# A change to a kernel

A Trainium2 kernel in raw Bass. Each change is traced through the code before it is run; then its result is given, and at the end why.

## The inputs

From the reference program:

~~~python
D_MODEL = 2048
BATCH = 1
SEQ = 256
DEPTH = 2
DIFF_HEADS = 8
DIFF_QK_DIM = 64
DIFF_V_DIM = 128
DIFF_WIDTH = DIFF_HEADS * DIFF_V_DIM
MLA_HEADS = 8
MLA_Q_RANK = 512
MLA_KV_RANK = 512
MLA_NOPE_DIM = 128
MLA_ROPE_DIM = 64
MLA_V_DIM = 128
MLA_WIDTH = MLA_HEADS * MLA_V_DIM
MIX_WIDTH = DIFF_WIDTH + MLA_WIDTH
IN_SIZES = (
    DIFF_HEADS * 2 * DIFF_QK_DIM,
    DIFF_HEADS * 2 * DIFF_QK_DIM,
    DIFF_WIDTH,
    DIFF_WIDTH,
    MLA_Q_RANK,
    MLA_KV_RANK,
    MLA_ROPE_DIM,
    MLA_WIDTH,
)
IN_WIDTH = sum(IN_SIZES)
ROPE_THETA = 10000.0
NUM_BUCKETS = 32
MAX_DISTANCE = 128
BLOCK_Q = 128
EPS = 1e-6
NEG_INF = -1e30
DEPTH_2 = 1
SSM_HEAD_DIM = 64
SSM_HEADS = D_MODEL // SSM_HEAD_DIM
D_SSM = SSM_HEADS * SSM_HEAD_DIM
SSM_GROUPS = 8
HEADS_PER_GROUP = SSM_HEADS // SSM_GROUPS
D_STATE = 128
CONV_WIDTH = 4
SSD_CHUNK = 128
D_XBC = D_SSM + 2 * SSM_GROUPS * D_STATE
ATT_HEAD_DIM = 128
ATT_HEADS = D_MODEL // ATT_HEAD_DIM
D_ATT = ATT_HEADS * ATT_HEAD_DIM
def setup_inputs(seed=0):
    out = dict(first_inputs(seed))
    for name, value in second_inputs(seed + 1).items():
        if name != "x":
            out[name + "_2"] = value
    return out
def setup_inputs(seed=0):
    import zlib
    import numpy as np
    out = dict(_drawn_inputs(seed))
    spreads = {}
    factors = {'diff_subln_g': 5.012, 'mla_q_norm_g': 8.0, 'mla_kv_norm_g': 8.0, 'conv_b_2': 5.491}
    for name, (base, spread) in spreads.items():
        noise = np.random.default_rng([zlib.crc32(name.encode()), seed]).standard_normal(out[name].shape)
        drawn = base * np.exp(spread * noise) if base else spread * noise
        out[name] = __import__('jax').numpy.asarray(drawn.astype(out[name].dtype))
    for name, factor in factors.items():
        out[name] = (out[name] * factor).astype(out[name].dtype)
    return out
~~~

## The kernel

This version passes the check below. Parts that the changes do not touch are left out, as marked.

~~~python
import math
from contextlib import ExitStack, contextmanager
import concourse.bass as bass
from concourse import mybir
F32 = mybir.dt.float32
F32R = mybir.dt.float32r
ALU = mybir.AluOpType
ACT = mybir.ActivationFunctionType
ET = mybir.EngineType
AX = mybir.AxisListType
P = 128
D = 2048
S = 256
T = S // P
DEPTH = 2
UNIT = 512
KC = 2
CHUNK = KC * UNIT
RING = 4
KT = D // P
UC = KT // KC
# ... lines 22 to 24 left out
DH, DQK, DV = 8, 64, 128
MH, NOPE, ROPE, MV = 8, 128, 64, 128
QR = KVR = 512
W_IN = 6208
SH, SG, HPG, SN = 32, 8, 4, 128
HD = 64
# ... lines 31 to 40 left out
B_PRE, B_MLP, B_SSM, B_CW, B_CB, B_DTB, B_AL, B_DS = 0, 16, 32, 48, 176, 208, 240, 272
B_N = 304
class Mark:
    def __init__(self, sem, n, frames):
        self.sem, self.n, self.frames = sem, n, frames
class Marks:
    def __init__(self, nc, plan):
        self.nc, self.plan, self.stack = nc, plan, []
        self.count, self.named = {}, {}
        self.eng = {"pe": nc.tensor, "act": nc.scalar, "dve": nc.vector, "pool": nc.gpsimd,
                    "sp": nc.sync}
        self.handle = {}
    def add(self, name, handle, start=0):
        self.handle[name], self.count[name] = handle, start
    def stride(self, frame, sem):
        return self.plan.get((frame, sem), 0)
    @contextmanager
    def loop(self, name, n, carry=()):
        for eng, names in carry:
            for m in names:
                if m in self.named:
                    self.wait(eng, self.named[m])
        start = dict(self.count)
        with self.nc.Fori(0, n, engines=(ET.PE, ET.Activation, ET.DVE, ET.Pool)) as i:
            frame = {"name": name, "var": i, "n": n, "live": True, "marks": {}}
            self.stack.append(frame)
            yield i
            self.stack.pop()
            frame["live"] = False
        for s in self.count:
            self.plan[(name, s)] = self.count[s] - start[s]
            self.count[s] = start[s] + n * (self.count[s] - start[s])
        for k, m in frame["marks"].items():
            self.plan[(name, "last", k)] = (m.sem, m.n)
    def done(self, ins, sem, name=None, by=1):
        ins.then_inc(self.handle[sem], by)
        self.count[sem] += by
        return self.keep(name, Mark(sem, self.count[sem], list(self.stack)))
    def keep(self, name, m):
        if name:
            self.named[name] = m
            for f in self.stack:
                f["marks"][name] = m
        return m
    def value(self, sem, n, frames, back=None):
        v = n
        for f in frames:
            st = self.stride(f["name"], sem)
            if f["live"]:
                k = f["var"]
                v = v + (k * st if st else 0)
                if f is back:
                    assert not self.plan.get("real") or n - st > 0, (sem, n, st)
# ... lines 94 to 97 left out
    def wait_value(self, eng, sem, v, alone=True):
        self.eng[eng].wait_ge(self.handle[sem], v)
        if alone and not isinstance(v, int):
            self.eng[eng].sem_inc(self.handle["holder_" + eng])
    def wait(self, eng, m):
        if m is not None:
            self.wait_value(eng, m.sem, self.value(m.sem, m.n, m.frames))
    def wait_last(self, eng, name):
# ... lines 106 to 110 left out
        last = self.plan.get((f["name"], "last", name))
        if last is None:
            return self.wait(eng, self.named.get(name))
        sem, n = last
        self.wait_value(eng, sem, self.value(sem, n, list(self.stack), back=f))
def build(nc, plan, x, layer_c, w_in, w_uq, w_ukv, w_out, rel_table, block_c, rows_c, w_in_2,
          w_out_2, w_up, w_down, c_ident, c_tri, c_mask, c_bucket, c_rope, out):
    with ExitStack() as ctx:
        def sb(name, shape, dt=F32):
            return ctx.enter_context(nc.sbuf_tensor(name, shape, dt))
        def sem(name):
            return ctx.enter_context(nc.semaphore(name))
        M = Marks(nc, plan)
        pe, act, dve, pool, sp = nc.tensor, nc.scalar, nc.vector, nc.gpsimd, nc.sync
        wait, done, last, keep = M.wait, M.done, M.wait_last, M.keep
        raw = sb("raw", [P, RING, CHUNK])
        w_hi = sb("w_hi", [P, RING, CHUNK], F32R)
        w_lo = sb("w_lo", [P, RING, CHUNK], F32R)
        a_hi = sb("a_hi", [P, KT, S], F32R)
        a_lo = sb("a_lo", [P, KT, S], F32R)
        b_hi = sb("b_hi", [P, 2 * GT, S], F32R)
        b_lo = sb("b_lo", [P, 2 * GT, S], F32R)
        xres = sb("xres", [P, T, D])
        ident = sb("ident", [P, P])
# ... lines 135 to 139 left out
        bc = sb("bc", [P, B_N])
        ARENA = 21 * 1024
        arena = sb("arena", [P, ARENA])
        stat = sb("stat", [P, 128])
        def cut(at, *shape):
            n = 1
            for v in shape:
                n *= v
            assert at + n <= ARENA, (at, n)
            ap = arena[:, at:at + n]
            if len(shape) == 2:
                return ap.rearrange("p (a b) -> p a b", b=shape[1])
            if len(shape) == 3:
                return ap.rearrange("p (a b c) -> p a b c", b=shape[1], c=shape[2])
            return ap
        pg = ctx.enter_context(nc.psum_tensor("pg", [P, 2, 2, 512], F32))
        pa = ctx.enter_context(nc.psum_tensor("pa", [P, 4, 512], F32))
        bias_dram = nc.dram_tensor("bias_scratch", (P, DH, 512), F32, kind="Internal").ap()
        for e in ("pe", "act", "dve", "pool"):
            M.add(e, sem(f"progress_{e}"), CREDIT)
            M.eng[e].sem_inc(M.handle[e], CREDIT)
        for e in ("pe", "act", "dve", "pool", "sp"):
            M.handle["holder_" + e] = sem(f"holder_{e}")
        landed = [sem(f"landed{s}") for s in range(RING)]
        M.add("rounded", sem("rounded"))
        M.add("split", sem("split"), RING)
        dve.sem_inc(M.handle["split"], RING)
        M.add("used", sem("used"))
        M.count["unit"] = 0
        M.add("out_a", sem("out_a"), 2)
        M.add("out_v", sem("out_v"), 2)
        act.sem_inc(M.handle["out_a"], 2)
# ... lines 172 to 177 stand in the diff
        def stream():
            c = [0]
            def load(src, n, k, base):
                s = c[0] % RING
                num = base + c[0]
                M.wait_value("sp", "split", num + 1)
                dst = raw[:, s, 0:k * n].rearrange("p (k n) -> p k n", k=k)
                sp.dma_start(dst, src.rearrange("(k p) n -> p k n", p=P)).then_inc(landed[s], 32)
# ... lines 186 to 194 left out
            with sp.Fori(0, DEPTH) as l:
# ... lines 196 to 205 left out
                def low_rank(w, c0, cn, h0, hn):
                    for j in range(2):
                        s = c[0] % RING
                        M.wait_value("sp", "split", lb + c[0] + 1)
                        for k in range(KC):
                            dst = raw[:, s, k * UNIT:(k + 1) * UNIT].rearrange("p (h c) -> p h c", h=hn)
                            r0 = (j * KC + k) * P
                            sp.dma_start(dst, w[r0:r0 + P, h0:h0 + hn, c0:c0 + cn]).then_inc(
# ... lines 214 to 255 left out
            for j in range(RING):
                s = (c[0] + j) % RING
                M.wait_value("sp", "split", c[0] + j + 1)
                sp.dma_start(raw[:, s, :].rearrange("p (k n) -> p k n", k=KC),
                             w_down[0:KC * P, 0:UNIT].rearrange("(k p) n -> p k n", p=P)).then_inc(
# ... lines 261 to 264 left out
        def split_next():
            s = M.count["rounded"] % RING
            M.count[f"landed{s}"] += 32
            M.wait_value("act", f"landed{s}", here(f"landed{s}"), alone=False)
            if chunk_no[0]:
                M.wait_value("act", "used", here("used"), alone=False)
            done(act.copy(w_hi[:, s, :], raw[:, s, :]), "rounded")
            M.wait_value("dve", "rounded", here("rounded"), alone=False)
# ... lines 273 to 275 left out
        def host(steps):
            hosted["at"], hosted["steps"] = 0, steps
            for f in steps.get(-1, ()):
                f()
        def multiply(emit):
            s = M.count["used"] % RING
            M.wait_value("pe", "split", here("used") + RING + 1, alone=False)
# ... lines 283 to 288 left out
        def column_chunk(s, k0, par, first, final, a0):
            ins = None
            for kk in range(KC):
                for f in range(4):
                    wh = w_hi[:, s, kk * UNIT + f * P:kk * UNIT + (f + 1) * P]
                    wl = w_lo[:, s, kk * UNIT + f * P:kk * UNIT + (f + 1) * P]
                    o = pg[:, par, f // 2, (f % 2) * S:(f % 2 + 1) * S]
                    ah, al = a_hi[:, a0 + k0 + kk, :], a_lo[:, a0 + k0 + kk, :]
                    for n, (l, r) in enumerate(((wh, ah), (wh, al), (wl, ah))):
                        ins = pe.matmul(o, l, r, start=(first and kk == 0 and f % 2 == 0 and n == 0),
# ... lines 299 to 304 stand in the diff
                wh, wl = w_hi[:, s, kk * n:(kk + 1) * n], w_lo[:, s, kk * n:(kk + 1) * n]
                for t in range(T):
                    ah = (act_hi or a_hi)[:, a0 + k0 + kk, t * P:(t + 1) * P]
                    al = (act_lo or a_lo)[:, a0 + k0 + kk, t * P:(t + 1) * P]
                    for m, (l, r) in enumerate(((ah, wh), (ah, wl), (al, wh))):
                        ins = pe.matmul(pg[:, par, t, 0:n], l, r,
                                        start=(first and kk == 0 and m == 0),
                                        stop=(final and kk == kc - 1 and m == 2))
            return ins
        def unit(kind, evac, chunks=UC, a0=0, n=UNIT, kc=KC, hi=None, lo=None, after=None):
            par = M.count["unit"] % 2
            M.wait_value("pe", "out_a", here("unit") + 1)
            M.wait_value("pe", "out_v", here("unit") + 1)
            for j in range(chunks):
# ... lines 319 to 324 stand in the diff
                multiply(emit)
            M.count["unit"] += 1
            complete = Mark("used", M.count["used"], list(M.stack))
            wait("act", complete)
            wait("dve", complete)
            a, v = evac(par)
            done(v, "out_v")
            done(a or after(), "out_a")
# ... lines 333 to 341 left out
        def fence(engines=("pe", "act", "dve", "pool"), on=("pe", "act", "dve", "pool"), gemm=True):
            for e in engines:
                for o in on + (("used", "out_a", "out_v") if gemm else ()):
                    M.wait_value(e, o, here(o))
        def rstd(ss, dst, width):
            n = ss.shape[1]
            m = done(dve.tensor_scalar(ss, ss, 1.0 / width, EPS, ALU.mult, ALU.add), "dve")
            wait("pool", m)
            return done(pool.tensor_tensor(dst, ss, cvals[:, 1:2].to_broadcast([P, n]), ALU.pow), "pool")
        def transposer(src, a0, gain=None, diag=None, banks=(0, 1, 2, 3), free=None):
            def turn(kp):
                b = banks[kp % len(banks)]
                last("pe", f"bank{b}")
                for kk in range(2):
                    for t in range(T):
                        k = 2 * kp + kk
                        o = pa[:, b, kk * S + t * P:kk * S + (t + 1) * P]
                        if diag is None:
                            ins = pe.transpose(o, src(t)[:, k * P:(k + 1) * P], ident[:, :])
                        else:
                            ins = pe.matmul(o, src(t)[:, k * P:(k + 1) * P], diag(t), start=True,
                                            stop=True)
                m = done(ins, "pe")
                wait("act", m)
                wait("dve", m)
                if free:
                    free(kp)
                if gain is None:
                    dst_h = a_hi[:, a0 + 2 * kp:a0 + 2 * kp + 2, :]
                    dst_l = a_lo[:, a0 + 2 * kp:a0 + 2 * kp + 2, :]
                    ps = pa[:, b, :].rearrange("p (k s) -> p k s", k=2)
                    h = done(act.copy(dst_h, ps), "act")
                    wait("dve", h)
                    return done(dve.tensor_tensor(dst_l, ps, dst_h.bitcast(F32), ALU.subtract), "dve",
                                f"bank{b}")
                for kk in range(2):
                    k = 2 * kp + kk
                    h = done(act.activation(a_hi[:, a0 + k, :], pa[:, b, kk * S:(kk + 1) * S], ACT.Copy,
                                            scale=gain[:, k:k + 1]), "act")
                wait("dve", h)
                for kk in range(2):
                    k = 2 * kp + kk
                    m = done(dve.scalar_tensor_tensor(a_lo[:, a0 + k, :], pa[:, b, kk * S:(kk + 1) * S],
                                                      gain[:, k:k + 1], a_hi[:, a0 + k, :].bitcast(F32),
                                                      ALU.mult, ALU.subtract), "dve", f"bank{b}")
                return m
            return turn
        def feed(turn, n, ahead=3):
            marks = {}
            def bring(kp):
                marks[kp] = turn(kp)
            steps = {k: [] for k in range(-1, n)}
            for kp in range(n):
                steps[max(kp - ahead, -1)].append(lambda kp=kp: bring(kp))
            for kp in range(n):
                steps[kp - 1].append(lambda kp=kp: wait("pe", marks[kp]))
            return steps
        def square_sums(srcs, tmps, ss):
            for i, (src, tmp) in enumerate(zip(srcs, tmps)):
                if i % 2 == 0:
                    a = done(act.activation(tmp, src, ACT.Square, accum_out=ss[:, i:i + 1]), "act")
                else:
# ... lines 404 to 423 stand in the diff
                last("pool", "scored")
                last("pool", "maxed")
                box["staged"] = stage()
            def score_step():
# ... lines 428 to 441 left out
                for mm in range(maps):
                    for i, (a, b, _) in enumerate(ROWS):
                        k = 2 * mm + i
                        m = done(act.activation(sc[e][:, mm, a:b], sc[e][:, mm, a:b], ACT.Exp,
                                                bias=neg[:, k:k + 1], accum_out=den[:, k:k + 1]), "act")
# ... lines 447 to 449 left out
            def turn_step():
                wait("pe", box["weighed"])
                last("pe", "pt_copied")
                for b in range(3):
                    ins = pe.transpose(pa[:, 2, b * P:(b + 1) * P], box["tile"][:, b * P:(b + 1) * P],
                                       ident[:, :])
                m = done(ins, "pe", f"turned{e}")
                wait("act", m)
                last("act", "applied")
                box["pt"] = done(act.copy(pt, pa[:, 2, 0:3 * P]), "act", "pt_copied")
# ... lines 460 to 466 stand in the diff
                m = done(pe.matmul(o[:, 1, :], pt[:, 2 * P:3 * P], v(1), start=False, stop=True), "pe",
                         "applied")
                if turned is not None:
                    last("dve", "out_turned")
# ... lines 471 to 483 stand in the diff
            steps = {-1: [heads[0][0]]}
            for i, (h, when) in enumerate(zip(heads, at)):
                for rank, slot in enumerate(when, 1):
                    fs = steps.setdefault(slot, [])
# ... lines 488 to 495 left out
        bias = cut(19456, DH, S)
        vec = cut(1024, DH, 512)
        diags = cut(18176, 4, P)
        rope = sb("rope", [P, T, 2, ROPE])
        vecs = bias_dram.rearrange("p h j -> (p h j)")
        skew = bass.AP(tensor=vecs.tensor, offset=vecs.offset + P - 1,
                       ap=[[DH * 512 - 1, P], [512, DH], [1, S]])
        for dst, src in ((bucket[0:33, :], c_bucket), (table[0:32, :], rel_table)):
            act.dma_start(dst, src).then_inc(M.handle["ld_table"], 16)
        M.count["ld_table"] = 2 * 16
        sp.dma_start(ident[:, :], c_ident).then_inc(M.handle["ld_x"], 16)
        for t in range(T):
            sp.dma_start(xres[:, t, :], x[t * P:(t + 1) * P, :]).then_inc(M.handle["ld_x"], 16)
        M.count["ld_x"] = 3 * 16
        for dst, src in ((tri[:, :], c_tri), (masks[:, :, :], c_mask), (bc[:, :], block_c),
                         (rope[:, :, :, :], c_rope)):
            act.dma_start(dst, src).then_inc(M.handle["ld_const"], 16)
# ... lines 513 to 516 left out
        M.wait_value("pe", "ld_table", M.count["ld_table"])
        wait("pe", m_tab)
        vmarks = {}
        for h in range(DH):
            if h >= 4:
                wait("pe", vmarks[h - 4])
            m = done(pe.matmul(pa[:, h % 4, :], table[0:33, h:h + 1].to_broadcast([33, P]),
                               bucket[0:33, :], start=True, stop=True), "pe")
# ... lines 525 to 536 stand in the diff
        for e in ("act", "dve"):
            wait(e, m)
        tok = cut(0, T, 8 * UNIT)
        qkT = cut(8 * 1024, 16, S)
# ... lines 541 to 546 stand in the diff
        q_s, k_s, b_st = (cut(16640 + S * i, S) for i in range(3))
        sc = [cut(17408, 2, 3 * P), cut(14 * 1024, 2, 3 * P)]
        w_s = cut(18176, 3 * P)
        pt_s = cut(18560, 3 * P)
# ... lines 551 to 562 stand in the diff
            for e in ("act", "dve"):
                M.wait_value(e, "ld_layer", here("ld_layer"))
            for i in range(2):
                m = done(dve.tensor_tensor_reduce(lamt[:, i, :], lc[:, C_LAM + 128 * i:C_LAM + 128 * i + 64],
                                                  lc[:, C_LAM + 128 * i + 64:C_LAM + 128 * i + 128], 1.0,
# ... lines 568 to 577 left out
            for i in range(4):
                unit("col", copy_cols(lambda half: qkT[:, 4 * i + 2 * half:4 * i + 2 * half + 2, :]))
            host({})
            for e in ("act", "dve", "pool"):
                M.wait_value(e, "ld_bias", M.count["ld_bias"])
                M.wait_value(e, "ld_const", M.count["ld_const"])
# ... lines 584 to 592 stand in the diff
            fence(("dve",))
            for t in range(T):
                za = tok[:, t, 1024:2048].rearrange("p (h v) -> p h v", h=DH)
                g = lc[:, C_SUB:C_SUB + DV].unsqueeze(1).to_broadcast([P, DH, DV])
                m = done(dve.scalar_tensor_tensor(za, za, lc[:, C_INIT + 1:C_INIT + 2], g,
                                                  ALU.mult, ALU.mult), "dve")
            wait("dve", m)
            def diff_head(h, e):
# ... lines 601 to 604 left out
                def score():
                    for mm in range(2):
                        r = slice(mm * DQK, (mm + 1) * DQK)
                        pe.matmul(pa[:, mm, 0:P], q_s[r, 0:P], k_s[r, 0:P], start=True, stop=True)
                        ins = pe.matmul(pa[:, mm, P:3 * P], q_s[r, P:S], k_s[r, 0:S], start=True,
# ... lines 610 to 625 left out
                def finish(_, o, rec, m, rm):
                    ss, rs = stat[:, 80:82], stat[:, 82:84]
# ... lines 628 to 635 left out
                    for t in range(T):
                        m = done(dve.scalar_tensor_tensor(og[:, t, :], o[:, t, :], rs[:, t:t + 1],
                                                          tok[:, t, bass.ds(h * DV + 1024, DV)],
                                                          ALU.mult, ALU.mult), "dve")
                    return m
# ... lines 641 to 647 stand in the diff
                for e in range(2):
                    unit("row", copy_rows(lambda t: tok[:, t, bass.ds(u * (2 * UNIT) + (2048 + e * UNIT),
                                                                      UNIT)]))
            host({})
            fence()
            norm_diag([tok[:, t, 2048 + UNIT * i:2048 + UNIT * (i + 1)] for i in range(2) for t in range(T)],
                      [tmp[:, t, UNIT * i:UNIT * (i + 1)] for i in range(2) for t in range(T)], QR)
# ... lines 655 to 661 stand in the diff
            host(steps)
            unit("row", copy_rows(lambda t: tok[:, t, 2048:2048 + UNIT]), chunks=2, a0=0)
            host({})
            fence(("dve",), on=())
# ... lines 666 to 688 left out
            def turn_roped():
# ... lines 690 to 696 left out
                for t in range(T):
                    ins = pe.transpose(pa[:, 2, t * P:(t + 1) * P], krd[:, t, :], ident[:, :])
# ... lines 699 to 704 left out
            host({3: [lambda: [wait("pe", m) for m in latent_kv]], 7: [turn_roped]})
            for i in range(4):
                unit("col", copy_cols(lambda half: qkT[:, 4 * i + 2 * half:4 * i + 2 * half + 2, :]),
                     chunks=2, a0=4 * (i // 2))
# ... lines 709 to 715 left out
            def latent_head(hp, e):
# ... lines 717 to 721 left out
                def score():
                    k_h = flat(qkT[:, bass.ds(hp * 4 + (MH + e), 1), :])
                    for (a, b, _), qc, nk in zip(ROWS, (slice(0, P), slice(P, S)), (P, S)):
                        pe.matmul(pa[:, 0, a:b], q_s[:, qc], k_h[:, 0:nk], start=True, stop=False)
                        ins = pe.matmul(pa[:, 0, a:b], b_st[r, qc], krT[r, 0:nk], start=False, stop=True)
# ... lines 727 to 746 left out
            fence(("pe",), gemm=False)
            with M.loop("out_diff", 2) as u:
                host(schedule([latent_head(u, e) for e in range(4)],
                              [(0, 2, 3, 4), (1, 3, 4, 5), (3, 5, 6, 7), (4, 6, 7, 7)]))
                for e in range(2):
# ... lines 752 to 781 stand in the diff
            unit("col", copy_cols(lambda half: qkT2[:, 4 * e + 2 * half:4 * e + 2 * half + 2, :]))
        host({})
        with M.loop("qk2", 3) as u:
            for e in range(2):
                unit("col", copy_cols(lambda half: qkT2[:, bass.ds(u * 8 + (8 + 4 * e + 2 * half), 2), :]))
# ... lines 787 to 808 left out
        with M.loop("z", 2) as u:
            host(schedule([dilated_head(u, e) for e in range(8)],
                          [(k, min(k + 2, 15), min(k + 3, 15)) for k in (0, 2, 4, 6, 8, 10, 11, 13)]))
            for e in range(2):
                unit("row", copy_rows(lambda t: z[:, t, bass.ds(u * (2 * UNIT) + e * UNIT, UNIT)]))
        host({})
        fence(("act", "dve", "pool"))
# ... lines 816 to 825 stand in the diff
        dtf = dt.rearrange("p t h -> p (t h)")
        dA = cut(A + 4 * n2, T, SH)
        acs = cut(A + 5 * n2, 3, SH)
        aneg = cut(A + 7 * n2, SH)
        def chain(ins):
# ... lines 831 to 849 left out
        chain(dve.tensor_tensor(v1, v1, s1, ALU.mult))
        chain(dve.tensor_scalar(dtf, dtf, 0.0, None, ALU.max))
        chain(dve.scalar_tensor_tensor(dtf, v1, 2.0, dtf, ALU.mult, ALU.add))
        m = chain(dve.scalar_tensor_tensor(dA, dt, -1.0, aneg.unsqueeze(1).to_broadcast([P, T, SH]),
                                           ALU.mult, ALU.mult))
# ... lines 855 to 860 stand in the diff
                     "pe")
            wait("dve", m)
            done(dve.tensor_copy(acs[:, 0, :], pa[:, 3, 0:SH]), "dve")
            chain(dve.tensor_copy(acs[:, 2, :], pa[:, 3, SH:2 * SH]))
            done(dve.tensor_tensor(acs[:, 1, :], acs[:, 0, :], pa[:, 3, 2 * SH:3 * SH], ALU.subtract),
# ... lines 866 to 886 left out
        def silu_tiles(u, e):
            wait("act", Mark("out_v", M.count["out_v"], list(M.stack)))
# ... lines 889 to 894 left out
        def turn_x(i):
            def step():
# ... lines 897 to 901 left out
                for kk in range(2):
                    for t in range(T):
                        ins = pe.transpose(pa[:, b, (t * 2 + kk) * P:(t * 2 + kk + 1) * P],
                                           xbc[:, 2 * i + kk, t * P:(t + 1) * P], ident[:, :])
                wait("act", done(ins, "pe"))
# ... lines 907 to 909 left out
        steps = {2 + 2 * i: [turn_x(i)] for i in range(8)}
        steps[19] = [dt_sums]
        last_unit = 3 * UC
        def tile_free(kp):
            M.wait_value("act", "used", M.count["used"])
        turn_y = transposer(lambda t: v2t[:, t, :], 0, banks=(2, 3), free=tile_free)
        for kp in range(UC):
            steps.setdefault(last_unit + kp, []).append(lambda kp=kp: turn_y(kp))
# ... lines 918 to 925 stand in the diff
        da_s = cut(G + 640, T, HPG)
        ac_s = cut(G + 656, 3, HPG)
        dec = cut(G + 1024, HPG, 3 * P)
        xdt = cut(G + 2560, T, HPG, HD)
# ... lines 930 to 936 stand in the diff
                last("pool", "scored")
                last("pool", "decayed")
                done(pool.tensor_copy(b_s, flat(xbc[:, bass.ds(g + 16, 1), :])), "pool")
                done(pool.tensor_copy(da_s, dA[:, :, bass.ds(g * HPG, HPG)]), "pool")
                box["staged"] = done(pool.tensor_copy(ac_s, acs[:, :, bass.ds(g * HPG, HPG)]), "pool")
            def score():
# ... lines 943 to 953 left out
                for r in range(HPG):
                    for t in range(T):
                        ins = pe.matmul(pa[:, 1 + r // 2, (r % 2) * S + t * P:(r % 2) * S + (t + 1) * P],
# ... lines 957 to 981 left out
            def apply():
# ... lines 983 to 985 left out
                for r in range(HPG):
# ... lines 987 to 989 left out
                    ins = pe.matmul(o[1], dec[:, r, 2 * P:3 * P], xdt[:, 1, r, :], start=False, stop=True)
# ... lines 991 to 995 left out
                zg = z[:, :, bass.ds(g * (HPG * HD), HPG * HD)]
                m = done(dve.tensor_tensor(yb, yb, zg, ALU.mult), "dve")
                wait("act", m)
                for t in range(T):
                    last("act", "junk")
                    m = done(act.activation(ysq, yb[:, t, :], ACT.Square, accum_out=stat[:, 28 + t:29 + t]),
                             "act", "junk")
                wait("dve", m)
# ... lines 1004 to 1011 stand in the diff
                d = [dst[:, t, bass.ds(u * (2 * UNIT) + e * UNIT, UNIT)] for t in range(T)]
                if not add:
                    return act.copy(d[0], pg[:, par, 0, :]), dve.tensor_copy(d[1], pg[:, par, 1, :])
# ... lines 1015 to 1053 stand in the diff
                             lambda t: diags[:, t, :]), UC))
        h_t = cut(0, 2, 2, UNIT)
        def up(b):
            def evac(par):
                for i in range(2):
# ... lines 1059 to 1084 left out
            for b in range(2):
                up(1 - b)
                down(b, f"down{b}")
        fence(("pe",), gemm=False)
        up(1)
# ... lines 1090 to 1096 stand in the diff
    return M.plan
def _rope_consts(np):
    pos = np.arange(S, dtype=np.float32)
    inv = (1.0 / (10000.0 ** (np.arange(0, ROPE, 2, dtype=np.float32) / ROPE))).astype(np.float32)
# ... lines 1101 to 1123 left out
    return np.stack([causal, dil], axis=1).astype(np.float32)
def kernel(**inputs):
# ... lines 1126 to 1129 left out
    def cols(v):
        return v.reshape(-1, P).T
    def rows(v):
# ... lines 1133 to 1159 left out
    for real in (False, True):
        plan["real"] = real
        nc = bacc.Bacc("TRN2", target_bir_lowering=False, num_devices=1)
        args = {k: nc.dram_tensor(f"in_{k}", v.shape, mybir.dt.from_np(v.dtype),
                                  kind="ExternalInput").ap() for k, v in arrays.items()}
# ... lines 1165 to 1168 left out
~~~

## The check

Each version is built for the chip and then run in the instruction-level simulator with its race detector on. The run must end, and the outputs must be finite and agree with the reference within bounds. A version can fail by a data race, a semaphore race, a deadlock, NaN or inf, wrong values, a read of memory that it has not written, or a refusal by the build. The simulator fills memory that was never written with NaN and refuses most reads of bytes that still belong to an earlier tile.

## Change 1, to the kernel above

~~~diff
--- before.py
+++ after.py
@@ -172,6 +172,7 @@
         dve.sem_inc(M.handle["out_v"], 2)
         for n in ("ld_x", "ld_table", "ld_const", "ld_layer", "ld_bias"):
             M.add(n, sem(n))
+        vec_out = sem("vec_out")
         stored = sem("stored")
         def here(name):
             return M.value(name, M.count[name], M.stack)
@@ -299,6 +300,15 @@
                                         stop=(final and kk == KC - 1 and n == 2),
                                         skip_group_check=True)
             return ins
+        def narrow_chunk(s, k0, par, first, final, n, kc):
+            ins = None
+            for kk in range(kc):
+                wh, wl = w_hi[:, s, kk * n:(kk + 1) * n], w_lo[:, s, kk * n:(kk + 1) * n]
+                ah, al = a_hi[:, k0 + kk, :], a_lo[:, k0 + kk, :]
+                for m, (l, r) in enumerate(((wh, ah), (wh, al), (wl, ah))):
+                    ins = pe.matmul(pg[0:n, par, 0, 0:S], l, r, start=(first and kk == 0 and m == 0),
+                                    stop=(final and kk == kc - 1 and m == 2))
+            return ins
         def row_chunk(s, k0, par, first, final, a0, act_hi=None, act_lo=None, n=UNIT, kc=KC):
             ins = None
             for kk in range(kc):
@@ -319,6 +329,9 @@
                 if kind == "col":
                     def emit(s):
                         return column_chunk(s, j * kc, par, j == 0, j == chunks - 1, a0)
+                elif kind == "narrow":
+                    def emit(s):
+                        return narrow_chunk(s, j * kc, par, j == 0, j == chunks - 1, n, kc)
                 else:
                     def emit(s):
                         return row_chunk(s, j * kc, par, j == 0, j == chunks - 1, a0, hi, lo, n, kc)
@@ -404,20 +417,48 @@
                     v = done(dve.tensor_tensor_reduce(tmp, src, src, 1.0, 0.0, ALU.mult, ALU.add,
                                                       ss[:, i:i + 1]), "dve")
             return a, v
+        parts = stat[:, 0:2 * T * 2].rearrange("p (t i) -> p t i", t=T)
+        def square_part(srcs, tmps, i):
+            M.wait_value("act", "out_v", here("out_v"))
+            for t in range(T):
+                m = done(act.activation(tmps[t], srcs[t], ACT.Square, accum_out=parts[:, t, i:i + 1]), "act",
+                         "parts")
+            return m
+        def sum_parts():
+            last("dve", "parts")
+            two = stat[:, 12:16].rearrange("p (t i) -> p t i", t=T)
+            ss = stat[:, 8:10].rearrange("p (t i) -> p t i", t=T)
+            wait("dve", done(dve.tensor_tensor(two, parts[:, :, 0:2], parts[:, :, 2:4], ALU.add), "dve"))
+            wait("dve", done(dve.tensor_tensor(ss, two[:, :, 0:1], two[:, :, 1:2], ALU.add), "dve"))
+            return stat[:, 8:10]
+        def diag_of(ready, n=T):
+            wait("dve", ready)
+            for i in range(n):
+                m = done(dve.tensor_scalar(diags[:, i, :], ident[:, :], stat[:, 40 + i:41 + i], None,
+                                           ALU.mult), "dve")
+            return m
         def norm_diag(srcs, tmps, width):
             n = len(srcs)
-            ss, rs = stat[:, 32:32 + n], stat[:, 40:40 + n]
-            for m in square_sums(srcs, tmps, ss):
-                wait("dve", m)
-            wait("dve", rstd(ss, rs, width))
-            for i in range(n):
-                m = done(dve.tensor_scalar(diags[:, i, :], ident[:, :], rs[:, i:i + 1], None, ALU.mult),
-                         "dve")
-            wait("pe", m)
+            for m in square_sums(srcs, tmps, stat[:, 32:32 + n]):
+                wait("dve", m)
+            wait("pe", diag_of(rstd(stat[:, 32:32 + n], stat[:, 40:40 + n], width), n))
+        def scaled_halves(ops, tmps):
+            done(dve.memset(parts, 0.0), "dve", "parts")
+            for t in range(T):
+                for i in range(1 + t):
+                    n = D // (1 + t)
+                    cols = slice(i * n, (i + 1) * n)
+                    m = done(ops(t, cols), "dve")
+                    last("act", "parts")
+                    wait("act", m)
+                    done(act.activation(tmps[t][:, cols], xres[:, t, cols], ACT.Square,
+                                        accum_out=parts[:, t, i:i + 1]), "act", "parts")
+            wait("pe", diag_of(rstd(sum_parts(), stat[:, 40:42], D)))
         ROWS = ((0, P, P), (P, 3 * P, 0))
         def head(e, stage, score, maps, mask, scale, weights, pt, v, finish, turned=None, dest=None):
             base = 64 + 32 * e
             n = 2 * maps
+            ot = pa[:, 1, 0:S] if maps == 1 else pa[:, 3, S:2 * S]
             mx, neg, den, rec = (stat[:, base + n * i:base + n * (i + 1)] for i in range(4))
             box = {}
             def stage_step():
@@ -460,7 +501,8 @@
             def apply_step():
                 wait("pe", box["pt"])
                 last("pe", "finished")
-                last("pe", "moved")
+                if maps == 2:
+                    last("pe", "moved")
                 o = pa[:, 3, 0:2 * P].rearrange("p (t v) -> p t v", t=2)
                 pe.matmul(o[:, 0, :], pt[:, 0:P], v(0), start=True, stop=True)
                 pe.matmul(o[:, 1, :], pt[:, P:2 * P], v(0), start=True, stop=False)
@@ -471,13 +513,14 @@
                 box["finished"] = keep("finished", finish(e, o, rec, m, box["rec"]))
             def move_step():
                 wait("pe", box["finished"])
+                last("pe", "moved")
                 for t in range(T):
-                    ins = pe.transpose(pa[:, 3, S + t * P:S + (t + 1) * P], turned[:, t, :], ident[:, :])
+                    ins = pe.transpose(ot[:, t * P:(t + 1) * P], turned[:, t, :], ident[:, :])
                 m = done(ins, "pe", "out_turned")
                 wait("act", m)
-                m = done(act.copy(dest[0], pa[:, 3, S:2 * S]), "act")
-                wait("dve", m)
-                done(dve.tensor_tensor(dest[1], pa[:, 3, S:2 * S], dest[0].bitcast(F32), ALU.subtract),
+                m = done(act.copy(dest[0], ot), "act")
+                wait("dve", m)
+                done(dve.tensor_tensor(dest[1], ot, dest[0].bitcast(F32), ALU.subtract),
                      "dve", "moved")
             return stage_step, score_step, turn_step, apply_step, move_step
         def schedule(heads, at):
@@ -525,12 +568,6 @@
             e, fn = (("act", act.copy), ("dve", dve.tensor_copy))[h % 2]
             wait(e, m)
             vmarks[h] = done(fn(vec[:, h, :], pa[:, h % 4, :]), e)
-        for h in (DH - 2, DH - 1):
-            wait("sp", vmarks[h])
-        sp.dma_start(bias_dram, vec[:, :, :]).then_inc(M.handle["ld_bias"], 16)
-        M.wait_value("sp", "ld_bias", 16)
-        sp.dma_start(bias[:, :, :], skew).then_inc(M.handle["ld_bias"], 16)
-        M.count["ld_bias"] = 32
         stream()
         for e in ("pe", "act", "dve"):
             M.wait_value(e, "ld_x", M.count["ld_x"])
@@ -541,6 +578,7 @@
         qrT = cut(12 * 1024, 4, S)
         krT = cut(13 * 1024, S)
         kr = cut(13 * 1024 + 256, T, ROPE)
+        kr_f = cut(13 * 1024 + 768, S)
         krd = cut(13 * 1024 + 512, T, 2 * ROPE)
         tmp = cut(8 * 1024, T, D)
         rt = cut(14 * 1024, T, 1152)
@@ -551,12 +589,19 @@
         og = cut(18944, T, P)
         junk = cut(19200, P)
         lamt = cut(19200, 2, 64)
-        def next_layer(l):
+        gain_f = cut(14 * 1024, D)
+        def load_layer(l):
             M.wait_value("pool", "dve", here("dve"))
             pool.dma_start(lc[:, :], layer_c[bass.ds(l * P, P), :]).then_inc(M.handle["ld_layer"], 16)
             M.count["ld_layer"] += 16
-            norm_diag([xres[:, t, :] for t in range(T)], [tmp[:, t, :] for t in range(T)], D)
-        next_layer(0)
+        load_layer(0)
+        norm_diag([xres[:, t, :] for t in range(T)], [tmp[:, t, :] for t in range(T)], D)
+        for h in (DH - 2, DH - 1):
+            wait("act", vmarks[h])
+        act.dma_start(bias_dram, vec[:, :, :]).then_inc(vec_out, 16)
+        pool.wait_ge(vec_out, 16)
+        pool.dma_start(bias[:, :, :], skew).then_inc(M.handle["ld_bias"], 16)
+        M.count["ld_bias"] = 16
         for _ in range(RING):
             split_next()
         with M.loop("layer", DEPTH) as l:
@@ -584,9 +629,9 @@
             with M.loop("v_za", 2) as u:
                 for e in range(2):
                     unit("row", copy_rows(lambda t: tok[:, t, bass.ds(u * (2 * UNIT) + e * UNIT, UNIT)]))
-            unit("row", lambda par: (act.copy(kr[:, 0, :], pg[:, par, 0, 0:ROPE]),
-                                     dve.tensor_copy(kr[:, 1, :], pg[:, par, 1, 0:ROPE])),
+            unit("narrow", lambda par: (act.nop(), dve.tensor_copy(kr_f[0:ROPE, :], pg[0:ROPE, par, 0, 0:S])),
                  chunks=2, n=ROPE, kc=KT // 2)
+            kr_there = Mark("out_v", M.count["out_v"], list(M.stack))
             fence(("act", "pool"), on=())
             for t in range(T):
                 m = done(act.activation(tok[:, t, 1024:2048], tok[:, t, 1024:2048], ACT.Silu), "act")
@@ -641,7 +686,8 @@
                 return head(0, stage, score, 2, b_st, DQK ** -0.5, weights, pt_s,
                             lambda t: tok[:, t, bass.ds(h * DV, DV)], finish, og,
                             (flat(b_hi[:, bass.ds(h, 1), :]), flat(b_lo[:, bass.ds(h, 1), :])))
-            fence(("pe",), gemm=False)
+            for b in range(4):
+                last("pe", f"bank{b}")
             with M.loop("c_zb", 2) as u:
                 host(schedule([diff_head(u * 4 + e, e) for e in range(4)],
                               [(0, 3, 4, 6), (4, 7, 8, 10), (7, 10, 11, 13), (11, 14, 15, 15)]))
@@ -655,7 +701,15 @@
             turn_c = [transposer(lambda t, i=i: tok[:, t, 2048 + UNIT * i:2048 + UNIT * (i + 1)], 4 * i,
                                  lc[:, gc:gc + 4], lambda t, i=i: diags[:, 2 * i + t, :],
                                  banks=(2 * i, 2 * i + 1)) for i, gc in ((0, C_QG), (1, C_KVG))]
+            def turn_kr():
+                wait("pe", kr_there)
+                for t in range(T):
+                    ins = pe.transpose(pa[:, 3, t * ROPE:(t + 1) * ROPE], kr_f[0:ROPE, t * P:(t + 1) * P],
+                                       ident[0:ROPE, 0:ROPE])
+                wait("act", done(ins, "pe"))
+                done(act.copy(kr, pa[:, 3, 0:T * ROPE].rearrange("p (t c) -> p t c", t=T)), "act", "bank3")
             steps = feed(turn_c[0], 2)
+            steps[0].insert(0, turn_kr)
             latent_kv = []
             steps[0].append(lambda: latent_kv.append(turn_c[1](0)))
             steps[1].append(lambda: latent_kv.append(turn_c[1](1)))
@@ -752,30 +806,36 @@
                     unit("row", add_x(u, e), chunks=UC // 2, hi=b_hi, lo=b_lo)
             host({})
             fence(("pe",), gemm=False)
-            with M.loop("out_latent", 2) as u:
+            fence(("pool",), gemm=False)
+            pool.dma_start(gain_f, rows_c[0:P, :]).then_inc(M.handle["ld_layer"], 16)
+            M.count["ld_layer"] += 16
+            for u in range(2):
                 for e in range(2):
                     unit("row", add_x(u, e), chunks=UC // 2, a0=8)
+                    i = 2 * u + e
+                    if i < 3:
+                        square_part([xres[:, t, i * UNIT:(i + 1) * UNIT] for t in range(T)],
+                                    [tmp[:, t, i * UNIT:(i + 1) * UNIT] for t in range(T)], i)
             fence()
-            next_layer(l + 1)
+            load_layer(l + 1)
+            square_part([xres[:, t, 3 * UNIT:] for t in range(T)], [tmp[:, t, 3 * UNIT:] for t in range(T)], 3)
+            wait("pe", diag_of(rstd(sum_parts(), stat[:, 40:42], D)))
         rows = cut(18 * 1024, D)
         def load_row(i):
             M.wait_value("pool", "dve", here("dve"))
             pool.dma_start(rows, rows_c[i * P:(i + 1) * P, :]).then_inc(M.handle["ld_layer"], 16)
             M.count["ld_layer"] += 16
-        load_row(0)
         tmp2 = cut(8 * 1024, T, D)
         xt, st = [xres[:, t, :] for t in range(T)], [tmp2[:, t, :] for t in range(T)]
         M.wait_value("dve", "ld_layer", here("ld_layer"))
-        for t in range(T):
-            m = done(dve.scalar_tensor_tensor(xres[:, t, :], xres[:, t, :], stat[:, 40 + t:41 + t], rows,
-                                              ALU.mult, ALU.mult), "dve")
-            if t == 0:
-                wait("act", m)
-        wait("dve", m)
         z = cut(0, T, D)
         qkT2 = cut(4 * 1024, 32, S)
         v2t = cut(12 * 1024, T, D)
-        norm_diag(xt, st, D)
+        done(dve.tensor_copy(stat[:, 42:44], stat[:, 40:42]), "dve")
+        wait("dve", Mark("dve", M.count["dve"], []))
+        scaled_halves(lambda t, c: dve.scalar_tensor_tensor(xres[:, t, c], xres[:, t, c],
+                                                            stat[:, 42 + t:43 + t], gain_f[:, c],
+                                                            ALU.mult, ALU.mult), st)
         host(feed(transposer(lambda t: xres[:, t, :], 0, bc[:, B_PRE:B_PRE + KT],
                              lambda t: diags[:, t, :]), UC))
         for e in range(2):
@@ -816,10 +876,17 @@
         for t in range(T):
             done(act.activation(z[:, t, :], z[:, t, :], ACT.Silu), "act")
         dt = cut(16 * 1024, T, SH)
-        unit("row", lambda par: (act.copy(dt[:, 0, :], pg[:, par, 0, 0:SH]),
-                                 dve.tensor_copy(dt[:, 1, :], pg[:, par, 1, 0:SH])),
+        dt_f = cut(16896, S)
+        unit("narrow", lambda par: (act.nop(), dve.tensor_copy(dt_f[0:SH, :], pg[0:SH, par, 0, 0:S])),
              chunks=1, n=SH, kc=KT)
-        fence(("act", "dve"), on=())
+        fence(("pe",), on=())
+        for t in range(T):
+            ins = pe.transpose(pa[:, 3, t * SH:(t + 1) * SH], dt_f[0:SH, t * P:(t + 1) * P],
+                               ident[0:SH, 0:SH])
+        m = done(ins, "pe")
+        wait("dve", m)
+        m = done(dve.tensor_copy(dt, pa[:, 3, 0:T * SH].rearrange("p (t c) -> p t c", t=T)), "dve", "bank3")
+        wait("dve", m)
         A = 16 * 1024 + 64
         n2 = T * SH
         v1, v2, s1, s2 = (cut(A + n2 * i, n2) for i in range(4))
@@ -855,6 +922,7 @@
         summed_dt = m
         def dt_sums():
             wait("pe", summed_dt)
+            last("pe", "bank3")
             pe.matmul(pa[:, 3, 0:SH], tri[:, :], dA[:, 0, :], start=True, stop=True)
             pe.matmul(pa[:, 3, SH:2 * SH], tri[:, :], dA[:, 1, :], start=True, stop=True)
             m = done(pe.matmul(pa[:, 3, 2 * SH:3 * SH], ones[:, :], dA[:, 0, :], start=True, stop=True),
@@ -918,8 +986,13 @@
         host(steps)
         for u in (2, 3):
             for e in range(2):
+                if (u, e) == (3, 1):
+                    fence(("pool",), on=("pe", "act", "dve"))
                 unit("col", conv(u, e), after=lambda: silu_tiles(u, e))
         host({})
+        for b in range(4):
+            last("pe", f"bank{b}")
+        last("pool", "bank3")
         G = 12 * 1024
         b_s = cut(G, S)
         c_m = cut(G + 256, 3 * P)
@@ -930,7 +1003,7 @@
         yb = cut(G + 3072, T, HPG * HD)
         ysq = cut(G + 3584, HPG * HD)
         mix = cut(4 * 1024, T, D)
-        def scan_group(g):
+        def scan_group(g, e):
             x_g = xs[:, :, bass.ds(g * (HPG * HD), HPG * HD)].rearrange("p t (r c) -> p t r c", r=HPG)
             box = {}
             def stage():
@@ -1004,8 +1077,9 @@
                 m = rstd(stat[:, 28:30], stat[:, 30:32], HPG * HD)
                 wait("dve", m)
                 for t in range(T):
-                    done(dve.tensor_scalar(zg[:, t, :], yb[:, t, :], stat[:, 30 + t:31 + t], None,
-                                           ALU.mult), "dve", "gated")
+                    m = done(dve.tensor_scalar(zg[:, t, :], yb[:, t, :], stat[:, 30 + t:31 + t], None,
+                                               ALU.mult), "dve", "gated")
+                keep(f"gated{e}", m)
             return stage, score, apply
         def put(dst, u, e, add):
             def evac(par):
@@ -1015,39 +1089,38 @@
                 done(dve.tensor_tensor(d[0], d[0], pg[:, par, 0, :], ALU.add), "dve")
                 return act.nop(), dve.tensor_tensor(d[1], d[1], pg[:, par, 1, :], ALU.add)
             return evac
-        fence()
         with M.loop("out_att", 2) as u:
-            g4 = [scan_group(u * 4 + e) for e in range(4)]
+            g4 = [scan_group(u * 4 + e, e) for e in range(4)]
             host({-1: [g4[0][0]], 0: [g4[0][1], g4[1][0]], 4: [g4[0][2], g4[1][1], g4[2][0]],
                   8: [g4[1][2], g4[2][1], g4[3][0]], 11: [g4[2][2]], 12: [g4[3][1]], 15: [g4[3][2]]})
             for e in range(2):
                 unit("row", put(mix, u, e, False))
         host({})
-        fence()
+        fence(("pool",))
         load_row(1)
-        host(feed(transposer(lambda t: z[:, t, :], 0, bc[:, B_SSM:B_SSM + KT]), UC))
-        for u in range(2):
-            for e in range(2):
-                unit("row", put(mix, u, e, True))
+        turn_z = transposer(lambda t: z[:, t, :], 0, bc[:, B_SSM:B_SSM + KT], banks=(0, 1, 2))
+        last("pe", "decayed")
+        def turn_group(kp):
+            last("pe", f"gated{max(kp - 4, 0)}")
+            return turn_z(kp)
+        host(feed(turn_group, UC))
+        tmp3 = cut(12 * 1024, T, D)
+        def gained(i):
+            c = slice(i * UNIT, (i + 1) * UNIT)
+            square_part([mix[:, t, c] for t in range(T)], [tmp3[:, t, c] for t in range(T)], i)
+            wait("dve", Mark("out_v", M.count["out_v"], []))
+            for t in range(T):
+                done(dve.tensor_tensor(tmp2[:, t, c], mix[:, t, c], rows[:, c], ALU.mult), "dve")
+        M.wait_value("dve", "ld_layer", here("ld_layer"))
+        for i in range(D // UNIT):
+            unit("row", put(mix, i // 2, i % 2, True))
+            gained(i)
         host({})
-        fence()
-        def add_normed(src, i):
-            M.wait_value("dve", "ld_layer", here("ld_layer"))
-            for t in range(T):
-                done(dve.tensor_tensor(tmp2[:, t, :], src[:, t, :], rows, ALU.mult), "dve")
-                m = done(act.activation(tmp3[:, t, :], src[:, t, :], ACT.Square,
-                                        accum_out=stat[:, t:t + 1]), "act")
-            wait("dve", m)
-            wait("dve", rstd(stat[:, 0:2], stat[:, 2:4], D))
-            ms = [done(dve.scalar_tensor_tensor(xres[:, t, :], tmp2[:, t, :], stat[:, 2 + t:3 + t],
-                                                xres[:, t, :], ALU.mult, ALU.add), "dve")
-                  for t in range(T)]
-            return ms
-        tmp3 = cut(12 * 1024, T, D)
-        ms = add_normed(mix, 1)
-        wait("act", ms[0])
-        wait("dve", ms[1])
-        norm_diag(xt, st, D)
+        m = rstd(sum_parts(), stat[:, 42:44], D)
+        wait("dve", m)
+        scaled_halves(lambda t, c: dve.scalar_tensor_tensor(xres[:, t, c], tmp2[:, t, c],
+                                                            stat[:, 42 + t:43 + t], xres[:, t, c],
+                                                            ALU.mult, ALU.add), st)
         done(dve.memset(mix, 0.0), "dve")
         load_row(2)
         host(feed(transposer(lambda t: xres[:, t, :], 0, bc[:, B_MLP:B_MLP + KT],
@@ -1090,7 +1163,16 @@
         down(0, "down_last0")
         down(1, "down_last1")
         fence()
-        for t, m in enumerate(add_normed(mix, 2)):
+        M.wait_value("dve", "ld_layer", here("ld_layer"))
+        for t in range(T):
+            done(dve.tensor_tensor(tmp2[:, t, :], mix[:, t, :], rows, ALU.mult), "dve")
+            m = done(act.activation(tmp3[:, t, :], mix[:, t, :], ACT.Square, accum_out=stat[:, t:t + 1]),
+                     "act")
+        wait("dve", m)
+        wait("dve", rstd(stat[:, 0:2], stat[:, 2:4], D))
+        for t in range(T):
+            m = done(dve.scalar_tensor_tensor(xres[:, t, :], tmp2[:, t, :], stat[:, 2 + t:3 + t],
+                                              xres[:, t, :], ALU.mult, ALU.add), "dve")
             wait("act", m)
             act.dma_start(out[t * P:(t + 1) * P, :], xres[:, t, :]).then_inc(stored, 16)
         act.wait_ge(stored, T * 16)
~~~

### Trace

**Step 1. Hunks in order.**
- `vec_out`: a new semaphore.
- `narrow_chunk` and kind "narrow": weights stationary, output `pg[0:n, par, 0, 0:S]`.
- `parts` = stat 0:8, `two` = 12:16, `ss` = 8:10; `square_part`, `sum_parts`, `diag_of`, `scaled_halves`.
- `ot`: bank 1 for one map, bank 3 upper half for two; the "moved" wait shifts.
- Bias transfer goes from SP to ACT then Pool; `ld_bias` count 32 becomes 16.
- `kr_f` at 14080..14336, `gain_f` at 14336..16384; `next_layer` is split up.
- kr unit is narrow; `turn_kr` uses bank 3.
- A pe fence before `c_zb` becomes four bank waits.
- `out_latent` is unrolled, with a `gain_f` load and squares in `tmp`.
- First post-layer norm uses `scaled_halves`.
- dt goes through `dt_f` at 16896..17152 and bank 3; `dt_sums` waits bank3.
- Fences around the scan are thinned; `gated{e}` marks; z feed on banks 0 to 2; `gained`.
- The final norm is inlined.

**Step 2. Narrow matmul.** For kr, kc=8 and n=64 give 512 columns per chunk; j=0 takes tiles 0..7 and j=1 takes 8..15. For dt, kc=16 and n=32 also give 512. The output is 64 or 32 partitions by 256 fp32, inside one bank. Start falls only on the first matmul and stop on the last. Only DVE reads `pg`, and `out_v` follows its copy, so the `act.nop()` on `out_a` hides no read. Legal.

**Step 3. Bias.** ACT waits `vmarks[6]` and `vmarks[7]`, which cover the older copies on each engine's FIFO. `pool.wait_ge(vec_out, 16)` separates DRAM write from read. Could `tok` (0..8192) overwrite `vec` (1024..5120) during that read? The first column units write `qkT` from 8192, and act, dve and pool wait `ld_bias` 16 before `v_za`. That wait implies the vec transfer ended.

**Step 4. kr path.** `kr_f` ends where `sc[1]` begins and starts where `krd` ends. `wait("pe", kr_there)` covers its producer. `turn_kr` writes bank 3 after the full `fence()`; `turn_c[1](1)` then finds bank3 held by the new ACT mark. ACT's copy precedes that unit's ACT evacuation, and `fence(("dve",), on=())` waits `out_a`, so DVE sees `kr`. The roping lines are left out; a Pool reader there cannot be checked.

**Step 5. Heads.** With maps=1 scores use bank 0, turns bank 2, apply bank 3, so bank 1 is free. `move_step` waits "moved" before reusing it. With maps=2 apply still waits "moved", needed because bank 3 is shared. Before `c_zb`, are the v tiles still ordered? Unit n waits `out_* >= n+1`, with a start of 2, so unit n-2 is evacuated: that is the last `v_za` unit. Apply runs no earlier than slot 4.

**Step 6. out_latent.** `fence(("pool",), gemm=False)` precedes the load over `sc[1]`/`rt`. Does layer 0's load land on layer 1's scratch? Counts are 16 at entry and +32 per trip; layer 1's act and dve wait 48 first. After the loop DVE waits 80, so `gain_f` is filled. Squares write `tmp` over `qkT`; ACT waits `out_v` of a unit issued after the pe fence, so heads have finished reading. Slices i=0..2, then 3 after the fence, cover 2048 columns.

**Step 7. scaled_halves.** memset zeroes eight parts. t=0 fills part 0; t=1 fills parts 0 and 1. ACT waits the DVE mark each time, which also covers the memset. In the first use the scalars are copied to 42:44 before rstd rewrites 40:42. In the second, `tmp2` columns are overwritten only after the DVE read of those columns. `diags[:, 0:2]` ends at 18432, where `rows` starts. `sum_parts` adds 0+2 and 1+3, then the two: correct.

**Step 8. dt.** pe waits `out_v` before transposing `dt_f`; DVE waits the transposes, then its own copy. Bank 3's earlier DVE readers precede `out_v`. Address question: A=16448, so `aneg` = A+448 = 16896..16928, which overlaps `dt_f`. A DVE-ordered writer of `aneg` comes after the wait on the transposes. An ACT writer issued with no DVE wait would race, and the act fence here was removed. The writing lines (831 to 849) are left out. The printed chain runs on DVE, and an exponential grouped with the one that follows dt would be held by it.

**Step 9. Into the scan.** Pool's first `b_s` write lands on `v2t`. `last("pool", "bank3")` is the mark of `turn_y(7)`, so all v2t reads are over. B tiles 16..23 come from u=2, covered by the fence before (3,1); `acs` comes from slot 19, before slot 24. C tiles 24..27 come from (3,0): out_att unit 0 waits two units back, exactly that one. Tiles 28..31 are needed only on the second trip.

**Step 10. Out of the scan.** z columns kp·256 belong to group kp. kp 0..3 wait `gated0` of u=1, later than all of u=0; kp 4..7 wait their own group. `a_hi` is rewritten after transposes on PE, and the Trainium skill's TensorE page states that matmuls start and complete in program order, so the previous unit's reads are finished. For `mix[:, 0]`, ACT wrote it in out_att unit i; z unit 4+i waits unit 2+i, so the DVE add is ordered. `rows` overwrites its area after a full Pool fence, and DVE waits `ld_layer`.

**Step 11. gained.** `out_v` sits on the second DVE add; the VectorE queue is FIFO, as the PSUM page says, so the first add is covered. `tmp3` over the scan scratch: DVE waited for the activation that writes `ysq` before it evacuated those units, and ACT waits `out_v` in `square_part`. `mix` is cleared after `sum_parts` waited for ACT's reads. load_row(2) waits DVE's count.

**Step 12. Weighing.** No printed line gives a failure. The riskiest new access is `dt_f` over `aneg`, closed for DVE by the wait on the transposes but not visibly for ACT; a data race there would come first. The next riskiest, Pool's `b_s` over `v2t`, is closed by `last("pool", "bank3")`. The forecast is a pass, with reserve for the unseen lines.

Verdict before the run: it passes the check (chance of passing: 69 in 100).

### Result

The version failed with a semaphore race.

~~~text
SemaphoreRace: Activation (I-3746) increments semaphore 116:out_a from 10 to 11 and is not ordered after PE (I-3888)'s wait for it >= 10, which can be met by Activation (I-3638) (incremented it to 10) and also by this update: on hardware the wait may pass after either.
~~~

## Trying a fix

`out_a` starts at 2. Four column units bring it to 6, and the four `v_za` units to 10, so I-3638 is the last `act.copy` of `v_za`. The kr unit's increment to 11 is I-3746; the change made it an `act.nop()`. I-3888 is the next unit's PE wait, the first in `c_zb`. A nop runs on the sequencer and does not wait for the copy before it, and the kr unit's `used` mark does not cover that copy. Its increment can therefore satisfy the wait for 10 while the copy still reads that `pg` half. The repair tried here orders the nop after increment 10: ACT waits for `out_a` first. The dt nop already follows `fence(("act", "dve", "pool"))`; the first z unit's nop follows, through `feed`, ACT copies queued after `out_att`.

~~~diff
--- before.py
+++ after.py
@@ -630,5 +630,8 @@
                 for e in range(2):
                     unit("row", copy_rows(lambda t: tok[:, t, bass.ds(u * (2 * UNIT) + e * UNIT, UNIT)]))
-            unit("narrow", lambda par: (act.nop(), dve.tensor_copy(kr_f[0:ROPE, :], pg[0:ROPE, par, 0, 0:S])),
+            def kr_evac(par):
+                M.wait_value("act", "out_a", here("out_a"))
+                return act.nop(), dve.tensor_copy(kr_f[0:ROPE, :], pg[0:ROPE, par, 0, 0:S])
+            unit("narrow", kr_evac,
                  chunks=2, n=ROPE, kc=KT // 2)
             kr_there = Mark("out_v", M.count["out_v"], list(M.stack))
~~~

`evac` runs before `done` raises the count, so `here("out_a")` is 10 in the first layer and follows the stride in the second. The copy that supplies it depends on nothing after it, so the wait cannot deadlock. Increment 11 then comes after increment 10, which closes the race. No count or space changes. The remaining risk is a second fault in left-out lines, above all an ACT write of `aneg` over `dt_f`, or the thinned fences around the scan. Chance of passing: 77 in 100.

The patched version passed the check.

The pass confirms that ordering the kr nop behind increment 10 removes the race; the left-out lines the forecast named raised nothing, and the patched version was not run on a chip. It cures the fault. ACT waits for `out_a` next anyway, in `fence(("act", "pool"), on=())`. "No count or space changes" misses `holder_act`: `wait_value` adds a `sem_inc` there.

## Why change 1 failed

An increment that a wait for at least a count did not count is safe when it is ordered after the wait, or after the increments that the wait counted. kr's was ordered after neither. Before the change it sat on an `act.copy`, queued behind unit 7's copy in ScalarE's strict FIFO; on a nop that order is gone.

An eight-chunk unit gets the order by another path: PE waits "split" for chunks that ACT rounded after the previous evacuation, `RING = 4` chunks ahead. kr has `chunks=2`, so both were rounded earlier. The old `fence(("pe",), gemm=False)` ordered PE after ACT's Silu marks, which follow kr.

Harm on a chip is unclear: the PSUM page says that a nop's increment is no completion signal, but kr's 48 matmuls lie between.

The trace in hindsight. Step 5 failed. It asked about the removed fence and closed on "unit n waits `out_* >= n+1`, with a start of 2, so unit n-2 is evacuated". That checks the number only. It did not ask which increments could supply it, nor whether kr's increment was ordered after unit 7's. The printed `chunks=2` against `RING = 4`, with `multiply` waiting on "split" for `here("used") + RING + 1`, shows that kr's chunks carry no news of unit 7's evacuation. The step also never listed what the old fence gave PE: the `act` and `dve` counts, which lie past both increments. Step 12's "No printed line gives a failure" falls with it.

Step 2 is too quick with "the `act.nop()` on `out_a` hides no read". It is true of unit 8's own output, but the same count also stands for unit 7's ACT copy, and the nop is not an engine instruction.

Step 8's address question, `dt_f` over `aneg`, stands unchanged in the patched version, which the check accepted.

To carry over. When a fence before a unit is replaced by narrower waits, list which increments can meet each counting wait that follows. Check that each increment the wait does not count is ordered after the wait or after the increments it counts, especially for a unit with no more chunks than the ring is deep, or one whose increment sits on a nop.
